# A change to a kernel

A Trainium2 kernel in Tile. Each change is traced through the code before it is run; then its result is given, and at the end why.

## The inputs

From the reference program:

~~~python
D_MODEL = 1024
BATCH = 1
SEQ = 256
DEPTH = 1
POOL_WIDTH = D_MODEL // 2
POOL_WINDOWS = (2, 4, 8, 16)
POOL_GROUPS = len(POOL_WINDOWS)
POOL_GROUP_DIM = POOL_WIDTH // POOL_GROUPS
HEAD_DIM = 64
ATTN_WIDTH = D_MODEL - POOL_WIDTH
ATTN_HEADS = ATTN_WIDTH // HEAD_DIM
MIX_WIDTH = POOL_WIDTH + ATTN_WIDTH
MOBA_BLOCK = 256
MOBA_TOPK = 3
Q_CHUNK = 128
ROPE_THETA = 10000.0
MEM_LEN = 256
XATTN_HEADS = 4
XATTN_HEAD_DIM = D_MODEL // XATTN_HEADS
D_FF = 2816
CONV_WIDTH = 3
EPS = 1e-6
GRID_W = 64
CTX_LEN = 256
N_HEADS = 6
QK_NOPE_DIM = 128
QK_ROPE_DIM = 64
V_HEAD_DIM = 128
Q_LORA_RANK = 384
KV_LORA_RANK = 256
MLA_WIDTH = N_HEADS * V_HEAD_DIM
FOURIER_GROUPS = 4
FOURIER_GROUP_DIM = 64
FOURIER_WIDTH = FOURIER_GROUPS * FOURIER_GROUP_DIM
MIX_WIDTH_2 = MLA_WIDTH + FOURIER_WIDTH
IN_PROJ_WIDTH = FOURIER_WIDTH + Q_LORA_RANK + KV_LORA_RANK + QK_ROPE_DIM
ROPE_BASE = 10000.0
Q_BLOCK = 128
N_EXPERTS = 32
TOP_K = 4
D_FF_2 = 1024
SWIGLU_LIMIT = 7.0
RMS_EPS = 1e-6
def setup_inputs(seed=0):
    out = dict(first_inputs(seed))
    for name, value in second_inputs(seed + 1).items():
        if name != "x":
            out[name + "_2"] = value
    return out
def setup_inputs(seed=0):
    import zlib
    import numpy as np
    out = dict(_drawn_inputs(seed))
    spreads = {}
    factors = {'q_norm_g': 2.785,
     'norm_xattn_g': 3.32,
     'xq_norm_g': 3.2,
     'conv_b': 4.195,
     'b_mod_2': 2.775,
     'norm_attn_pre_2': 3.139,
     'norm_attn_post_2': 3.244,
     'norm_ffn_post_2': 5.172,
     'norm_q_lat_2': 7.01,
     'norm_kv_lat_2': 5.187,
     'b_router_2': 3.148,
     'b_gate_2': 8.0,
     'b_up_2': 8.0,
     'b_down_2': 8.0}
    for name, (base, spread) in spreads.items():
        noise = np.random.default_rng([zlib.crc32(name.encode()), seed]).standard_normal(out[name].shape)
        drawn = base * np.exp(spread * noise) if base else spread * noise
        out[name] = __import__('jax').numpy.asarray(drawn.astype(out[name].dtype))
    for name, factor in factors.items():
        out[name] = (out[name] * factor).astype(out[name].dtype)
    return out
~~~

## The kernel

This version passes the check below. Parts that the changes do not touch are left out, as marked.

~~~python
from contextlib import ExitStack
import numpy as np
import concourse.bass as bass
import concourse.tile as tile
from concourse import mybir
from concourse._compat import with_exitstack
F32 = mybir.dt.float32
F32R = mybir.dt.float32r
BF16 = mybir.dt.bfloat16
I32 = mybir.dt.int32
U32 = mybir.dt.uint32
AF = mybir.ActivationFunctionType
# ... lines 13 to 17 left out
P = 128
T = 256
D = 1024
KD = D // P
DFF = 2816
NFF = DFF // P
NE = 32
SLOTS = 64
# ... lines 26 to 129 left out
for _k, _w in CHUNKS.items():
    CHUNK_AT[_k] = _o
# ... lines 132 to 138 stand in the diff
    flat = np.empty((WTOT,), np.float32)
    def put(key, a):
        a = np.ascontiguousarray(a).reshape(-1)
        assert a.size == P * CHUNKS[key], (key, a.shape)
        flat[CHUNK_AT[key]:CHUNK_AT[key] + a.size] = a
    def groups(name, w, order):
        v = w.reshape(2, 4, P, -1, 512)
        for g, src in enumerate(order):
            for h in range(2):
# ... lines 148 to 154 stand in the diff
    for j in range(4):
        c = np.arange(256 * j, 256 * j + 256)
        cols("w_out", i["w_out"][0], j, c)
        cols("w_xo", i["w_xo"][0], j, c)
    for j in range(NFF):
# ... lines 160 to 195 left out
class Program:
    def __init__(self):
        self.items = []
        self.filler = []
    def do(self, fn, *w):
        self.items.append((fn, w))
    def later(self, fn, *w):
        self.filler.append((fn, w))
    def fill(self, n):
        self.items += self.filler[:n]
        del self.filler[:n]
@with_exitstack
def network(ctx: ExitStack, tc: tile.TileContext, A, stage=99, dbg=None):
# ... lines 209 to 211 left out
    keep = ctx.enter_context(tc.tile_pool(name="keep", bufs=1, side="left"))
    small = ctx.enter_context(tc.tile_pool(name="small", bufs=2, side="left"))
    ring = [ctx.enter_context(tc.tile_pool(name="ringA", bufs=RING_A, side="left"))]
    def new(pool, shape, dt=F32, *, name, tag=None, bufs=None):
        kw = {}
        if bufs is not None:
            kw["bufs"] = bufs
        return pool.tile(shape, dt, name=name, tag=tag or name, **kw)
    pools = {}
    def open_pool(name, **kw):
        def fn():
            pools[name] = tc.alloc_tile_pool(name=name, bufs=2, reuse_waits="tile", **kw)
        return fn
    def close_pool(name):
        def fn():
            pools.pop(name).release()
        return fn
    def here(shape, dt=F32, **kw):
        return new(pools["stage"], shape, dt, **kw)
# ... lines 231 to 235 left out
    def V(name, j=0):
        return vec[:, VEC[name] + j:VEC[name] + j + 1]
    ident = C("ident", P)
# ... lines 239 to 257 left out
    def split(hi, lo, src, scale=None):
        if scale is None:
            nc.scalar.activation(hi, src, AF.Copy)
            nc.vector.tensor_tensor(lo, src, hi.bitcast(F32), op=ALU.subtract)
        else:
            nc.scalar.activation(hi, src, AF.Identity, scale=scale)
            nc.vector.scalar_tensor_tensor(lo, src, scale, hi.bitcast(F32), op0=ALU.mult, op1=ALU.subtract)
# ... lines 265 to 271 stand in the diff
    con["conA"] = new(keep, [P, NCON["conA"]], name="conA", tag="k8a")
    nc.scalar.dma_start(xT, A["xT"])
    nc.gpsimd.dma_start(vec, A["vec"])
    nc.gpsimd.dma_start(con["con"], A["con"])
    nc.gpsimd.dma_start(con["conA"], A["conA"])
    def bcast(name, n):
        t = new(keep, [P, n], name=name)
        nc.gpsimd.dma_start(t, bass.AP(tensor=A[name].tensor, offset=A[name].offset, ap=[[0, P], [1, n]]))
# ... lines 280 to 285 stand in the diff
    nc.gpsimd.memset(wf, 0.0)
    for g in range(4):
        o = 64 * (g % 2)
        nc.gpsimd.dma_start(wf[o:o + 64, g // 2, o:o + 64], A["w_fourier"][g])
    rows = new(keep, [P, 4, 512], name="rows", tag="k8b")
# ... lines 291 to 297 left out
    order = []
    where = {}
    def load_chunk(i):
        key = order[i]
# ... lines 302 to 305 left out
        W[key] = [w, None, None]
    def convert_chunk(i):
        key = order[i]
        if key[0][0] == "w_mod":
            return
        n = CHUNKS[key[0]]
        w = W[key][0]
        wh = new(pools["base"], [P, 2048], F32R, name="wh", bufs=HL)
        wl = new(pools["base"], [P, 2048], F32R, name="wl", bufs=HL)
        for o in range(0, n, 1024):
            e = min(n, o + 1024)
            split(wh[:, o:e], wl[:, o:e], w[:, o:e])
        W[key][1:] = [wh, wl]
    def emit():
        for n, (fn, w) in enumerate(prog.items):
            for key in w:
                where[key] = len(order)
# ... lines 323 to 337 stand in the diff
        nc.tensor.matmul(o, sl, mh, start=False, stop=stop, **kw)
    def mm_tok(o, ah, al, t, k, wh, wl, start, stop):
        a, b = ah[:, k, t * P:(t + 1) * P], al[:, k, t * P:(t + 1) * P]
        nc.tensor.matmul(o, a, wh, start=start, stop=False)
        nc.tensor.matmul(o, b, wh, start=False, stop=False)
        nc.tensor.matmul(o, a, wl, start=False, stop=stop)
    def groups(name, n_groups, acts, nk, n, ps_tag, done, width=512, how="do", tag=()):
        per = -(-nk // 2) if nk > 4 else nk
        def piece(g, h, halves):
# ... lines 347 to 363 stand in the diff
            for h in range(halves):
                yield piece(g, h, halves), g, h
    def tmp512(tag, bufs):
        return new(pools["base"], [P, 512], name=tag, bufs=bufs)
    def sumsq_col(src, name):
        acc = tmp512("sqacc", 1)
        for j in range(4):
            sq = tmp512("hsq", 3) if j else acc
            nc.scalar.activation(sq, src[:, 2 * j:2 * j + 2].rearrange("p a b -> p (a b)"), AF.Square)
            if j:
                nc.vector.tensor_tensor(acc, acc, sq, op=ALU.add)
        a2 = new(pools["base"], [P, T], name="sqsum", bufs=1)
# ... lines 376 to 382 stand in the diff
        nc.vector.tensor_copy(s, ps[:, 0:2])
        r0 = rms_scale(s, D, 2, name)
        r = new(keep, [P, 2], name="R_" + name)
# ... lines 386 to 397 stand in the diff
        h = new(pools["base"], [P, KD, T], F32R, name="ah")
        l = new(pools["base"], [P, KD, T], F32R, name="al")
        S[name] = (h, l)
# ... lines 401 to 406 left out
        ps = bank(tag)
# ... lines 408 to 410 left out
    def prep():
# ... lines 412 to 418 left out
        for i in range(2):
            for t in range(2):
                nc.vector.tensor_tensor(rope[:, i, t, 0], C("rope_c", 64, 64 * t), qkg[:, i], op=ALU.mult)
                for a in range(2):
                    nc.vector.tensor_tensor(rope[:, i, t, 1, 32 * a:32 * a + 32],
                                            C("rope_s", 32, 64 * t + 32 * a),
# ... lines 425 to 430 stand in the diff
        S["R0sq"] = r2
        prep()
    prog.do(open_pool("stage", side="right"))
    prog.do(lambda: start())
    def head_norm(ps, R, R2, t, nh, dh, dst):
# ... lines 436 to 440 left out
        nc.vector.tensor_scalar(a, s, R2[:, t:t + 1], 1.0 / dh, op0=ALU.mult, op1=ALU.mult)
        nc.vector.tensor_scalar(a, a, EPS, None, op0=ALU.add)
        y = rsqrt(a, nh, "h")
        nc.vector.tensor_scalar(y, y, R[:, t:t + 1], None, op0=ALU.mult)
# ... lines 445 to 460 stand in the diff
                                    rope[:, g, t, 1, 32 * a:32 * a + 32][:, None, :].to_broadcast([P, 8, 32]),
                                    op=ALU.mult)
        nc.vector.tensor_tensor(r3, r3, b, op=ALU.add)
        S["rot", g, t] = rot
    def in_trans(g):
        for t in range(2):
            ps = transposes(S.pop(("rot", g, t)), range(4))
            dst = (S["qT"], S["kT"])[g]
# ... lines 469 to 476 stand in the diff
        for i in range(2):
            hp = 2 * hq + i
            for j in range(2):
                r = slice(64 * j, 64 * j + 64)
                nc.tensor.matmul(bs[j][:, i * 256:i * 256 + W_], S["qT"][r, hp, t * P:(t + 1) * P],
# ... lines 482 to 516 left out
        ps = bank("a")
# ... lines 518 to 525 left out
                    nc.tensor.matmul(dst, S["v1"][:, kt, (2 * hp + j) * 64:(2 * hp + j) * 64 + 64], a,
                                     start=kt == 0, stop=kt == 1)
# ... lines 528 to 530 left out
    def pool_a(i):
        if i == 0:
            acts("mix1")
        ps = bank("m")
        for j in range(2):
            g = 2 * i + j
            for kt in range(2):
                nc.tensor.matmul(ps[:, j * 256 + kt * P:(j + 1) * 256], S["u1"][:, kt, g * P:(g + 1) * P],
                                 C("band", 256 - kt * P, g * 384 + kt * 256), start=kt == 0, stop=kt == 1)
        b = here([P, 2, T], name="pooled")
        nc.scalar.activation(b, ps.rearrange("p (a b) -> p a b", a=2), AF.Copy)
        S["pooled", i] = b
    def pool_b(i):
        b = S.pop(("pooled", i))
        ps = bank("m")
        h, l = S["mix1"]
        for j in range(2):
            g = 2 * i + j
            nc.tensor.matmul(ps[:, j * 256:(j + 1) * 256], S["poolw"][:, g], b[:, j], start=True, stop=True)
            split(h[:, g], l[:, g], ps[:, j * 256:(j + 1) * 256], V("pool_s", g))
    modT = new(keep, [P, 3, 16, 2], name="modT")
    def mod_step(r, k):
        def fn(w):
# ... lines 554 to 560 stand in the diff
                                 start=k == 0, stop=k == 7)
            if k == 7:
                m = tmp512("mrow", 2)
                nc.vector.tensor_tensor(m, ps, rows[:, r], op=ALU.add)
                S["mrow", r] = m
        return fn
    def mod_cols(r):
        m = S["mrow", r]
        ps = transposes(m, range(4))
# ... lines 570 to 603 left out
    def head_trans(key, g, dst, gname):
        dst = S[dst]
        for t in range(2):
            ps = transposes(S.pop((key, g, t)), range(4))
            p4 = ps.rearrange("p (h d t) -> p h d t", h=2, d=2)
            d4 = dst[:, 4 * g:4 * g + 4, t * P:(t + 1) * P].rearrange("p (h d) t -> p h d t", h=2)
            for dt in range(2):
                nc.scalar.activation(d4[:, :, dt], p4[:, :, dt], AF.Identity, scale=V(gname, dt))
# ... lines 612 to 631 stand in the diff
    prog.do(lambda: trans1(1, 0))
    prog.fill(1)
    prog.do(lambda: pv1(1))
    prog.do(close_pool("stage"))
    prog.do(open_pool("stage", side="right"))
    prog.do(lambda: mem_load())
    def add_out(name, key, src, nxt, gname, stat):
        def piece(j):
            def fn(w):
# ... lines 641 to 644 left out
                wh = w[1].rearrange("p (k n) -> p k n", k=KD)
                wl = w[2].rearrange("p (k n) -> p k n", k=KD)
                ps = bank("a")
                for i in range(2):
                    o = ps[:, i * 256:(i + 1) * 256]
# ... lines 650 to 660 stand in the diff
        acc = S[stat, "acc"]
        if j == 0:
            nc.scalar.activation(acc, xs, AF.Square)
        else:
            sq = tmp512("hsq", 3)
# ... lines 666 to 672 left out
    def end_stat(stat):
        acc = S.pop((stat, "acc"))
        a2 = new(pools["base"], [P, T], name="sqsum", bufs=1)
        nc.vector.tensor_tensor(a2, acc[:, :T], acc[:, T:], op=ALU.add)
        S[stat] = col_stat(a2, stat)
        r2 = new(keep, [P, 2], name=stat + "sq")
        nc.vector.tensor_tensor(r2, S[stat], S[stat], op=ALU.mult)
        S[stat + "sq"] = r2
# ... lines 681 to 683 left out
    def xq_done(g, t, ps):
        qn = here([P, 512], name="kn", bufs=4)
# ... lines 686 to 688 left out
        ps = bank("a")
# ... lines 690 to 702 left out
        ps = transposes(p.rearrange("p a b -> p (a b)"), range(4))
        nc.scalar.activation(S["ptx", g][:, :, :, t * P:(t + 1) * P],
                             ps.rearrange("p (a b t) -> p a b t", a=2, b=2), AF.Copy)
    def xpv(g):
# ... lines 707 to 710 left out
        for i in range(2):
# ... lines 712 to 718 left out
            split(h[:, 2 * hd:2 * hd + 2].rearrange("p a b -> p (a b)"),
                  l[:, 2 * hd:2 * hd + 2].rearrange("p a b -> p (a b)"), ps)
# ... lines 721 to 726 stand in the diff
    prog.do(xq[3][0], (("w_xq", 1, 1), 0))
    for fn, g, h in xm[:3]:
# ... lines 729 to 732 left out
    for fn, g, h in xm[3:5]:
# ... lines 734 to 742 left out
    prog.do(lambda: xscores(1, 0))
# ... lines 744 to 753 stand in the diff
    add_out("w_xo", "w_xo", "att2", "x2", "ffn_g", "R2")
    def ffn_start():
        S["Rb"] = rows_bcast(S["R2"], "R2")
        S["pads"] = []
        for i in range(2):
            pad = here([P, 2, T + 2], name="pad%d" % i, bufs=1)
            S["pads"].append(pad)
            nc.vector.memset(pad[:, :, 0:2], 0.0)
    def up(j):
        def fn(w):
            h, l = S["x2"]
            wh = w[1].rearrange("p (k n) -> p k n", k=KD)
            wl = w[2].rearrange("p (k n) -> p k n", k=KD)
            ps = bank("m")
            for i in range(2):
                for k in range(KD):
# ... lines 770 to 796 stand in the diff
                S["acc"] = [bank("a") for _ in range(4)]
            acc = S["acc"]
            wh = w[1].rearrange("p (k n) -> p k n", k=2)
# ... lines 800 to 833 stand in the diff
        h, l = acts(name)
        Rb = rows_bcast(R, name)
        for k in range(KD):
            tf = tmp512("hsq", 3)
            t, f = tf[:, :T], tf[:, T:]
            nc.vector.tensor_tensor(t, src[:, k], Rb, op=ALU.mult)
            nc.scalar.activation(f, t, AF.Identity, bias=modT[:, 0, k, s:s + 1], scale=A1[:, s, k:k + 1])
            split(h[:, k], l[:, k], f)
    def ctx_start():
# ... lines 843 to 850 stand in the diff
        nc.scalar.activation(sq[:, :n], ps[:, :n], AF.Square, accum_out=s)
        r = rms_scale(s, n, 1, name)
        y = here([P, n], name="lat%d" % n, bufs=2)
        nc.scalar.activation(y, ps[:, :n], AF.Identity, scale=r)
        return y
    def kv_done(side):
        def done(g, t, ps):
            S["kvl", side, t] = latent(ps, 256, t, "kv")
            kr = here([P, 2, 2, 32], name="kr")
            if side:
                for i in range(2):
                    nc.vector.tensor_copy(kr[:, i].rearrange("p a b -> p (a b)"), ps[:, 256:320])
            else:
                rotate(ps[:, 256:320].rearrange("p (h a b) -> p h a b", h=1, a=2), t, kr[:, 0:1], 1)
                nc.vector.tensor_copy(kr[:, 1], kr[:, 0])
            S["kr", side, t] = kr
        return done
    def rotate(src, t, dst, nh):
        co = C("ax_c", 32, 32 * t)[:, None, :].to_broadcast([P, nh, 32])
        si = C("ax_s", 32, 32 * t)[:, None, :].to_broadcast([P, nh, 32])
        tmp = tmp512("hsq", 3)[:, :64 * nh].rearrange("p (h a b) -> p h a b", h=nh, a=2)
# ... lines 872 to 874 left out
        nc.vector.tensor_tensor(tmp[:, :, 1], src[:, :, 0], si, op=ALU.mult)
# ... lines 876 to 883 stand in the diff
            for i in range(2):
                nc.tensor.transpose(ps[:, i * P:(i + 1) * P], y[:, i * P:(i + 1) * P], ident)
            nc.tensor.transpose(ps[:, 256:384], S.pop(("kr", side, t)).rearrange("p a b c -> p (a b c)"), ident)
            for i in range(2):
                split(h[:, i, t * P:(t + 1) * P], l[:, i, t * P:(t + 1) * P], ps[:, i * P:(i + 1) * P], V("kvl_g", i))
            nc.scalar.activation(S["krT"][:, side * 256 + t * P:side * 256 + (t + 1) * P], ps[:, 256:384], AF.Copy)
        S["kv", side] = (h, l)
    def kv_up_k(side):
        def fn(w):
            h, l = S["kv", side]
# ... lines 894 to 900 stand in the diff
                        mm3(ps[:, j * 256:(j + 1) * 256], wh[:, k, hd * P:(hd + 1) * P], wl[:, k, hd * P:(hd + 1) * P],
                            h[:, k], l[:, k], k == 0, k == 1)
                nc.scalar.activation(S["knT"][:, 2 * i:2 * i + 2, side * 256:side * 256 + 256],
                                     ps.rearrange("p (a b) -> p a b", a=2), AF.Copy)
        return fn
    def kv_up_v(side):
        def fn(w):
            h, l = S.pop(("kv", side))
            wh = w[1][:, :1536].rearrange("p (k n) -> p k n", k=2)
# ... lines 910 to 933 stand in the diff
    def q_done(g, t, ps):
        S["ql", t] = latent(ps, 384, t, "q")
    for fn, g, h in groups("in2_q", 1, "x3", KD, 384, "a", q_done):
        prog.do(fn, (("in2_q", h), 0))
    prog.do(lambda: kv_trans(0))
    def four_in(w):
        h, l = S["x3"]
        wh = w[1].rearrange("p (k n) -> p k n", k=KD)
        wl = w[2].rearrange("p (k n) -> p k n", k=KD)
# ... lines 943 to 959 left out
    def q_rope(w):
        h, l = S["q"]
        wh = w[1][:, :1152].rearrange("p (k n) -> p k n", k=3)
        wl = w[2][:, :1152].rearrange("p (k n) -> p k n", k=3)
# ... lines 964 to 970 left out
    def q_nope(i):
        def fn(w):
            h, l = S["q"]
            wh = w[1][:, :1152].rearrange("p (k n) -> p k n", k=3)
            wl = w[2][:, :1152].rearrange("p (k n) -> p k n", k=3)
            for j in range(3):
                ps = bank("a")
                for k in range(3):
                    mm3(ps[:, :256], wh[:, k, j * P:(j + 1) * P], wl[:, k, j * P:(j + 1) * P], h[:, k], l[:, k],
                        k == 0, k == 2)
                nc.scalar.activation(S["qnT"][:, 3 * i + j], ps[:, :256], AF.Copy)
# ... lines 982 to 991 left out
    def mscores(hp, t):
        bs = [bank("a"), bank("a")]
# ... lines 994 to 997 left out
            nc.tensor.matmul(bs[j], S["qrT"][r, hp, t * P:(t + 1) * P], S["krT"][r, :], start=False, stop=True)
# ... lines 999 to 1014 left out
    def mpv(hp):
        pt = [S.pop(("ptm", 2 * hp + j)) for j in range(2)]
        ps = bank("a")
        for j in range(2):
            hd = 2 * hp + j
            for kt in range(4):
                nc.tensor.matmul(ps[:, j * 256:(j + 1) * 256], S["v2"][:, kt, hd * P:(hd + 1) * P], pt[j][:, kt],
                                 start=kt == 0, stop=kt == 3)
        h, l = S["mix2"]
# ... lines 1024 to 1030 stand in the diff
        nc.scalar.activation(f, ps, AF.Copy)
# ... lines 1032 to 1038 stand in the diff
        nc.scalar.activation(g, ps[:, :T], AF.Copy)
# ... lines 1040 to 1046 stand in the diff
    def x3_tok(i):
        t, half = divmod(i, 2)
# ... lines 1049 to 1055 stand in the diff
    prog.do(close_pool("stage"))
    prog.do(open_pool("stage", side="right"))
# ... lines 1058 to 1093 left out
        nc.scalar.activation(sq, ps, AF.Square, accum_out=ssq[:, t, g:g + 1])
# ... lines 1095 to 1109 left out
    for fn, g, h in groups("w_out2", 2, "mix2", KD, 512, "a", mix_done):
# ... lines 1111 to 1116 left out
    nc.vector.scalar_tensor_tensor(A2, modT[:, 2, 0:8, 0], 1.0, vec[:, VEC["ffnpre_g"]:VEC["ffnpre_g"] + 8],
                                   op0=ALU.add, op1=ALU.mult)
    sh2 = modT[:, 1, 8:16, 0]
    mw = ctx.enter_context(tc.tile_pool(name="mw", bufs=2, side="right", reuse_waits="tile"))
    ring.append(ctx.enter_context(tc.tile_pool(name="ringB", bufs=RING_B, side="left", reuse_waits="tile")))
# ... lines 1122 to 1131 stand in the diff
    NB1, NB2 = RING_A, RING_B
    def load_to(n):
        while state["n"] < min(n, len(seq)):
# ... lines 1135 to 1148 left out
    G = new(mw, [P, 2, P], name="G", bufs=1)
# ... lines 1150 to 1155 left out
    for t in range(2):
        hT = new(mw, [P, KD, P], name="hT", tag="xs2")
        for half in range(2):
# ... lines 1159 to 1161 left out
            for k in range(4):
                j = 4 * half + k
                nc.scalar.activation(hT[:, j], ps[:, k * P:(k + 1) * P], AF.Identity, bias=sh2[:, j:j + 1],
                                     scale=A2[:, j:j + 1])
# ... lines 1166 to 1202 left out
    def init_y():
        gt = new(mw, [NE, T], name="gt", bufs=1)
        bdn = new(mw, [NE, D], name="bdn", tag="xs2")
        nc.gpsimd.dma_start(bdn, A["b_down"])
        ps = pbank("d", 2)
        for t in range(2):
            nc.tensor.transpose(ps[:, t * P:(t + 1) * P], G[:, t], ident)
        nc.scalar.activation(gt, ps[:NE, :T], AF.Copy)
        for t in range(2):
            for h in range(2):
                ps = pbank("y", 2)
                nc.tensor.matmul(ps, gt[:, t * P:(t + 1) * P], bdn[:, 512 * h:512 * h + 512], start=True, stop=True)
                nc.vector.tensor_copy(y[:, t, 512 * h:512 * h + 512], ps)
    def select(es, b):
        n = len(es)
        sel = new(mw, [P, 2, n, SLOTS], name="sel%d" % n)
# ... lines 1219 to 1222 left out
        xs = new(mw, [P, KD, n * SLOTS], name="xs%d" % n, bufs=n)
        per = 512 // (n * SLOTS)
        for q in range(KD // per):
            ps = pbank("y", 2)
            for i in range(per):
                j = q * per + i
                for t in range(2):
                    nc.tensor.matmul(ps[:, i * n * SLOTS:(i + 1) * n * SLOTS], xn[:, t, j * P:(j + 1) * P],
                                     sel[:, t].rearrange("p a b -> p (a b)"), start=t == 0, stop=t == 1)
            for i in range(per):
                j = q * per + i
# ... lines 1234 to 1249 stand in the diff
        for m in range(2):
            ps = pbank("g", 3)
# ... lines 1252 to 1262 left out
            if m == 0:
                g = new(mw, [P, 512], name="hg", tag="h", bufs=4)
                nc.vector.tensor_scalar(g, ps, 7.0, None, op0=ALU.min)
                s = new(mw, [P, 512], name="hs", tag="h", bufs=4)
                nc.scalar.activation(s, g, AF.Sigmoid, scale=1.702)
                nc.vector.tensor_tensor(g, g, s, op=ALU.mult)
        u = new(mw, [P, 512], name="hu", tag="h", bufs=4)
# ... lines 1270 to 1276 stand in the diff
            nc.tensor.transpose(ps[:, q * P:(q + 1) * P], a[:, q:512:4], ident)
        nc.scalar.activation(aT, ps.rearrange("p (a b) -> p a b", a=4), AF.Copy)
        po = pbank("d", 2)
        for c in range(4):
            w = chunk[e, 2, c]
# ... lines 1282 to 1323 stand in the diff
        r2 = rms_scale(s2, D, 1, "y")
        nc.vector.scalar_tensor_tensor(y[:, t], y[:, t], r2, gates[:, 1], op0=ALU.mult, op1=ALU.mult)
        nc.vector.tensor_tensor(y[:, t], y[:, t], x4[:, t], op=ALU.add)
# ... lines 1327 to 1356 left out
def kernel(**inputs):
# ... lines 1358 to 1362 left out
    A = {k: nc.dram_tensor(k + "_dram", v.shape, mybir.dt.from_np(v.dtype), kind="ExternalInput").ap()
         for k, v in arrays.items()}
    A["out"] = nc.dram_tensor("out_dram", (T, D), F32, kind="ExternalOutput").ap()
# ... lines 1366 to 1369 left out
~~~

## The check

Each version is built for the chip and then run in the instruction-level simulator with its race detector on. The run must end, and the outputs must be finite and agree with the reference within bounds. A version can fail by a data race, a semaphore race, a deadlock, NaN or inf, wrong values, a read of memory that it has not written, or a refusal by the build. The simulator fills memory that was never written with NaN and refuses most reads of bytes that still belong to an earlier tile. Tile gives a tile its slot at its first write; tiles of one tag take their slots in the order in which the code first writes them, while other ready work may be reordered; a deadlock over slots is found when the kernel is built.

## Change 1, to the kernel above

~~~diff
--- before.py
+++ after.py
@@ -132,7 +132,7 @@
     _o += P * _w
 WTOT = _o
 RING_A = 4
-RING_B = 11
+RING_B = 9
 HL = 2
 MOD_PERM = np.arange(D).reshape(P, KD).T.reshape(-1)
 def pack_weights(i):
@@ -148,7 +148,7 @@
                 put((name, g, h), v[h, :, :, src, :].transpose(1, 0, 2))
     def cols(name, w, j, c):
         put((name, j), w.reshape(KD, P, -1)[:, :, c].transpose(1, 0, 2))
-    groups("w_in", i["w_in"][0], (1, 2, 3, 0))
+    groups("w_in", i["w_in"][0], (1, 0, 2, 3))
     groups("w_xq", i["w_xq"][0], (0, 1))
     groups("w_xkv", i["w_xkv"][0], (0, 1, 2, 3))
     groups("w_out2", i["w_out_2"][0], (0, 1))
@@ -265,7 +265,7 @@
     open_pool("base", side="right")()
     open_pool("psum", space=bass.MemoryType.PSUM)()
     def bank(tag):
-        return new(pools["psum"], [P, 512], name="ps_" + tag, tag=tag, bufs={"a": 4, "m": 2, "f": 2}[tag])
+        return new(pools["psum"], [P, 512], name="ps_" + tag, tag=tag, bufs={"a": 4, "m": 2, "f": 1, "g": 1}[tag])
     prog = Program()
     S = {}
     W = {}
@@ -280,6 +280,11 @@
         return t
     qkg = bcast("qkg", 128).rearrange("p (a b) -> p a b", a=2)
     brt = bcast("b_router", NE)
+    wrt = new(keep, [P, KD, NE], name="wrt")
+    bexp = new(keep, [P, 512], name="bexp")
+    def late_loads():
+        nc.gpsimd.dma_start(wrt, A["w_router"])
+        nc.gpsimd.dma_start(bexp, A["b_exp"])
     cT = new(keep, [P, 8, 32], name="cT")
     nc.gpsimd.dma_start(cT, A["cT"])
     wf = new(keep, [P, 2, P], name="wf")
@@ -323,15 +328,22 @@
                 order.append(key)
         nl = nv = 0
         for fn, w in prog.items:
-            last = where[w[-1]] if w else None
-            if last is not None:
-                while nl < min(len(order), last + RING_A):
+            after = None
+            if w:
+                at = where[w[-1]]
+                while nl < min(len(order), at + RING_A):
                     load_chunk(nl)
                     nl += 1
-                while nv < min(len(order), last + HL):
+                while nv <= at:
                     convert_chunk(nv)
                     nv += 1
-            fn(*[W.pop(k) for k in w])
+            after = fn(*[W.pop(k) for k in w])
+            if w:
+                while nv < min(len(order), at + 1 + HL) and nv < nl:
+                    convert_chunk(nv)
+                    nv += 1
+            if callable(after):
+                after()
     def mm3(o, sh, sl, mh, ml, start, stop, **kw):
         nc.tensor.matmul(o, sh, mh, start=start, stop=False, **kw)
         nc.tensor.matmul(o, sh, ml, start=False, stop=False, **kw)
@@ -347,17 +359,18 @@
             def fn(w):
                 ah, al = S[acts]
                 if h == 0:
-                    S[name, g] = [bank(ps_tag), bank(ps_tag)]
+                    S[name, g] = [bank(ps_tag[0]), bank(ps_tag[-1])]
                 wh = w[1][:, :per * n].rearrange("p (k n) -> p k n", n=n)
                 wl = w[2][:, :per * n].rearrange("p (k n) -> p k n", n=n)
-                for k in range(per):
+                todo = [(k, t) for k in range(per) for t in range(2)]
+                if h == halves - 1:
+                    todo.sort(key=lambda x: x[1])
+                for k, t in todo:
                     kk = h * per + k
-                    for t in range(2):
-                        mm_tok(S[name, g][t][:, :n], ah, al, t, kk, wh[:, k], wl[:, k], kk == 0, kk == nk - 1)
+                    mm_tok(S[name, g][t][:, :n], ah, al, t, kk, wh[:, k], wl[:, k], kk == 0, kk == nk - 1)
                 if h == halves - 1:
-                    for t in range(2):
-                        done(g, t, S[name, g][t])
-                    del S[name, g]
+                    bs = S.pop((name, g))
+                    return lambda: [done(g, t, bs[t]) for t in range(2)]
             return fn
         halves = nk // per
         for g in range(n_groups):
@@ -376,7 +389,7 @@
         nc.vector.tensor_tensor(a2, acc[:, :T], acc[:, T:], op=ALU.add)
         return col_stat(a2, name)
     def col_stat(acc, name):
-        ps = bank("m")
+        ps = bank("f")
         for t in range(2):
             nc.tensor.matmul(ps[:, t:t + 1], acc[:, t * P:(t + 1) * P], C("ones", 1), start=True, stop=True)
         s = new(small, [P, 2], name="cs_s")
@@ -386,12 +399,12 @@
         nc.vector.tensor_copy(r, r0)
         return r
     def rows_bcast(r, name):
-        ps = bank("m")
+        ps = bank("f")
         for t in range(2):
             rb = new(pools["base"], [P, P], name="rb")
             nc.vector.tensor_scalar(rb, C("ones", P), r[:, t:t + 1], None, op0=ALU.mult)
             nc.tensor.matmul(ps[:, t * P:(t + 1) * P], rb, ident, start=True, stop=True)
-        b = here([P, T], name="Rb", bufs=1)
+        b = here([P, T], name="Rb_" + name, bufs=1)
         nc.scalar.activation(b, ps[:, :T], AF.Copy)
         return b
     def acts(name):
@@ -425,6 +438,7 @@
                                             qkg[:, i, 32 - 32 * a:64 - 32 * a], op=ALU.mult)
     def start():
         split_in("x", xT, "mix_g")
+    def start_stat():
         S["R0"] = sumsq_col(xT, "x0")
         r2 = new(keep, [P, 2], name="R0sq")
         nc.vector.tensor_tensor(r2, S["R0"], S["R0"], op=ALU.mult)
@@ -445,16 +459,17 @@
         nc.vector.tensor_tensor(dst.rearrange("p (h d) -> p h d", h=nh), ps.rearrange("p (h d) -> p h d", h=nh),
                                 y[:, :, None].to_broadcast([P, nh, dh]), op=ALU.mult)
     def in_done(g, t, ps):
-        if g >= 2:
-            nc.scalar.activation((S["v1"], S["u1"])[g - 2][:, t], ps, AF.Identity, scale=S["R0"][:, t:t + 1])
+        if g in (1, 3):
+            nc.scalar.activation(S["u1" if g == 1 else "v1"][:, t], ps, AF.Identity, scale=S["R0"][:, t:t + 1])
             return
+        g //= 2
         rope = S["rope"]
-        qn = here([P, 512], name="qn")
+        qn = here([P, 512], name="qn", bufs=1)
         head_norm(ps, S["R0"], S["R0sq"], t, 8, 64, qn)
         q3 = qn.rearrange("p (h d) -> p h d", h=8)
         rot = here([P, 512], name="rot", bufs=4)
         r3 = rot.rearrange("p (h d) -> p h d", h=8)
-        b = here([P, 8, 64], name="rotb")
+        b = here([P, 8, 64], name="rotb", bufs=1)
         nc.vector.tensor_tensor(r3, q3, rope[:, g, t, 0][:, None, :].to_broadcast([P, 8, 64]), op=ALU.mult)
         for a in range(2):
             nc.vector.tensor_tensor(b[:, :, 32 * a:32 * a + 32], q3[:, :, 32 - 32 * a:64 - 32 * a],
@@ -469,8 +484,16 @@
             nc.scalar.activation(dst[:, :, t * P:(t + 1) * P], ps.rearrange("p (a b) -> p a b", a=4), AF.Copy)
     for fn, g, h in groups("w_in", 4, "x", KD, 512, "a", in_done):
         prog.do(fn, (("w_in", g, h), 0))
-        if h == 0 and g >= 2:
-            prog.do(lambda g=g: in_trans(g - 2))
+        if g == 0 and h == 0:
+            prog.do(lambda: start_stat())
+        if g == 2 and h == 0:
+            prog.do(lambda: in_trans(0))
+            prog.do(lambda: pool_a(0))
+        if g == 3 and h == 0:
+            prog.do(lambda: pool_a(1))
+            prog.do(lambda: pool_b(0))
+    prog.do(lambda: pool_b(1))
+    prog.do(lambda: in_trans(1))
     def scores1(hq, t):
         W_ = P * (t + 1)
         bs = [bank("a"), bank("a")]
@@ -554,7 +577,7 @@
             if r == 0 and k == 0:
                 nc.scalar.activation(cT, cT, AF.Silu)
             if k == 0:
-                S["mod"] = bank("f")
+                S["mod"] = bank("g")
             ps = S["mod"]
             for g in range(4):
                 nc.tensor.matmul(ps[32 * g:32 * g + 32, :], cT[:, k, :], w[0][:, 512 * g:512 * g + 512],
@@ -612,20 +635,16 @@
     for r in range(3):
         for k in range(8):
             prog.later(mod_step(r, k), (("w_mod", r, k), 0))
-            if r and k == 2:
-                prog.later(lambda r=r: mod_cols(r - 1))
+            if r == 2 and k == 2:
+                prog.later(lambda: mod_cols(1))
     prog.later(lambda: mod_cols(2))
     prog.do(lambda: scores1(0, 1))
     prog.do(lambda: scores1(0, 0))
-    prog.do(lambda: pool_a(0))
-    prog.do(lambda: pool_a(1))
-    prog.fill(2)
+    prog.fill(3)
     prog.do(lambda: trans1(0, 1))
     prog.do(lambda: scores1(1, 1))
     prog.do(lambda: trans1(0, 0))
     prog.do(lambda: scores1(1, 0))
-    prog.do(lambda: pool_b(0))
-    prog.do(lambda: pool_b(1))
     prog.do(lambda: pv1(0))
     prog.fill(1)
     prog.do(lambda: trans1(1, 1))
@@ -650,11 +669,10 @@
                     for k in range(KD):
                         mm3(o, wh[:, k, i * P:(i + 1) * P], wl[:, k, i * P:(i + 1) * P], h[:, k], l[:, k],
                             k == 0, k == KD - 1)
-                residual(ps, j, nxt, gname, stat)
+                return lambda: residual(ps, j, nxt, gname, stat)
             return fn
         for j in range(4):
             prog.do(piece(j), ((key, j), 0))
-        prog.do(lambda: end_stat(stat))
     def residual(ps, j, nxt, gname, stat):
         xs = xT[:, 2 * j:2 * j + 2].rearrange("p a b -> p (a b)")
         nc.vector.tensor_tensor(xs, xs, ps, op=ALU.add)
@@ -721,6 +739,7 @@
     xq = list(groups("w_xq", 2, "x1", KD, 512, "a", xq_done))
     xm = list(groups("w_xkv", 4, "mem", KD, 512, "a", mem_done))
     prog.do(xq[0][0], (("w_xq", 0, 0), 0))
+    prog.do(lambda: end_stat("R1"))
     prog.do(lambda: mem_start())
     prog.do(xq[1][0], (("w_xq", 0, 1), 0))
     prog.do(xq[2][0], (("w_xq", 1, 0), 0))
@@ -744,10 +763,10 @@
     prog.do(xm[7][0], (("w_xkv", 3, 1), 0))
     prog.do(lambda: xscores(1, 1))
     prog.do(lambda: xpv(0))
-    prog.fill(4)
+    prog.fill(2)
     prog.do(lambda: xtrans(1, 0))
     prog.do(lambda: xtrans(1, 1))
-    prog.fill(2)
+    prog.fill(1)
     prog.do(lambda: xpv(1))
     prog.do(close_pool("stage"))
     prog.do(open_pool("stage", side="right"))
@@ -770,27 +789,32 @@
                     mm3(ps[:, i * 256:(i + 1) * 256], wh[:, k, i * P:(i + 1) * P], wl[:, k, i * P:(i + 1) * P],
                         h[:, k], l[:, k], k == 0, k == KD - 1)
             if j == 0:
-                ffn_start()
-            u = S["pads"][j % 2]
-            nc.vector.tensor_tensor(u[:, :, 2:], ps.rearrange("p (a b) -> p a b", a=2),
-                                    S["Rb"][:, None, :].to_broadcast([P, 2, T]), op=ALU.mult)
-            c = here([P, 2, T], name="cv")
-            for i in range(2):
-                n = j + NFF * i
-                nc.scalar.activation(c[:, i], u[:, i, 2:], AF.Identity, bias=V("cb", n), scale=V("cw2", n))
-                nc.vector.scalar_tensor_tensor(c[:, i], u[:, i, 1:T + 1], V("cw1", n), c[:, i],
-                                               op0=ALU.mult, op1=ALU.add)
-                nc.vector.scalar_tensor_tensor(c[:, i], u[:, i, 0:T], V("cw0", n), c[:, i],
-                                               op0=ALU.mult, op1=ALU.add)
-            sg = here([P, T], name="sg")
-            nc.scalar.activation(sg, c[:, 0], AF.Silu)
-            a = here([P, T], name="ga")
-            nc.vector.tensor_tensor(a, sg, c[:, 1], op=ALU.mult)
-            gh = here([P, T], F32R, name="gh", bufs=4)
-            gl = here([P, T], F32R, name="gl", bufs=4)
-            split(gh, gl, a)
-            S["g", j] = (gh, gl)
+                S["up0"] = ps
+                return lambda: end_stat("R2")
+            if j == 1:
+                return lambda: (ffn_start(), up_done(0, S.pop("up0")), up_done(1, ps))
+            return lambda: up_done(j, ps)
         return fn
+    def up_done(j, ps):
+        u = S["pads"][j % 2]
+        nc.vector.tensor_tensor(u[:, :, 2:], ps.rearrange("p (a b) -> p a b", a=2),
+                                S["Rb"][:, None, :].to_broadcast([P, 2, T]), op=ALU.mult)
+        c = here([P, 2, T], name="cv")
+        for i in range(2):
+            n = j + NFF * i
+            nc.scalar.activation(c[:, i], u[:, i, 2:], AF.Identity, bias=V("cb", n), scale=V("cw2", n))
+            nc.vector.scalar_tensor_tensor(c[:, i], u[:, i, 1:T + 1], V("cw1", n), c[:, i],
+                                           op0=ALU.mult, op1=ALU.add)
+            nc.vector.scalar_tensor_tensor(c[:, i], u[:, i, 0:T], V("cw0", n), c[:, i],
+                                           op0=ALU.mult, op1=ALU.add)
+        sg = here([P, T], name="sg")
+        nc.scalar.activation(sg, c[:, 0], AF.Silu)
+        a = here([P, T], name="ga")
+        nc.vector.tensor_tensor(a, sg, c[:, 1], op=ALU.mult)
+        gh = here([P, T], F32R, name="gh", bufs=4)
+        gl = here([P, T], F32R, name="gl", bufs=4)
+        split(gh, gl, a)
+        S["g", j] = (gh, gl)
     def down(j):
         def fn(w):
             if j == 0:
@@ -800,34 +824,27 @@
             wl = w[2].rearrange("p (k n) -> p k n", k=2)
             lastj = j == NFF // 2 - 1
             gs = [S.pop(("g", 2 * j + kk)) for kk in range(2)]
-            if lastj:
-                S["R3", "acc"] = tmp512("sqacc", 1)
             loop = [(kk, n) for kk in range(2) for n in range(8)]
             if lastj:
-                loop = [(kk, n) for n in range(8) for kk in range(2)]
+                loop.sort(key=lambda x: x[1])
+                S["R3", "acc"] = tmp512("sqacc", 1)
             for kk, n in loop:
                 mm3(acc[n // 2][:, (n % 2) * 256:(n % 2) * 256 + 256], wh[:, kk, n * P:(n + 1) * P],
                     wl[:, kk, n * P:(n + 1) * P], gs[kk][0], gs[kk][1],
                     j == 0 and kk == 0 and n % 2 == 0, lastj and kk == 1, skip_group_check=True)
-                if lastj and kk == 1 and n % 2:
-                    residual(acc[n // 2], n // 2, None, None, "R3")
+            if lastj:
+                return lambda: [residual(acc[n], n, None, None, "R3") for n in range(4)]
         return fn
-    for j in range(NFF):
-        prog.do(up(j), (("w_up", j), 0))
-        if j >= 2 and j % 2 == 0:
-            prog.do(down(j // 2 - 1), (("w_down", j // 2 - 1), 0))
-    prog.do(down(NFF // 2 - 1), (("w_down", NFF // 2 - 1), 0))
     A1 = new(keep, [P, 2, 8], name="A1")
     def ctx_load():
+        S["ctxT"] = here([P, KD, T], name="ctxT", bufs=1)
+        nc.gpsimd.dma_start(S["ctxT"], A["ctxT"])
+    def mla_new():
         con["conM"] = new(keep, [P, NCON["conM"]], name="conM", tag="k8a")
         nc.gpsimd.dma_start(con["conM"], A["conM"])
-        S["ctxT"] = here([P, KD, T], name="ctxT", bufs=1)
-        nc.gpsimd.dma_start(S["ctxT"], A["ctxT"])
-        mla = pools["mla"]
-        S["knT"] = new(mla, [P, 6, 512], name="knT", bufs=1)
-        S["krT"] = new(mla, [P, 512], name="krT", bufs=1)
-        S["v2"] = new(mla, [P, 4, 768], name="v2", bufs=1)
-        S["qrT"] = new(mla, [P, 3, T], name="qrT", bufs=1)
+        S["knT"] = new(pools["mla"], [P, 6, 512], name="knT", bufs=1)
+        S["v2"] = new(pools["mla"], [P, 4, 768], name="v2", bufs=1)
+        S["qrT"] = new(pools["mla"], [P, 3, T], name="qrT", bufs=1)
         qu = new(keep, [P, 8, T], name="qu", tag="k8b")
         S["qnT"], S["u2"] = qu[:, 0:6], qu[:, 6:8]
     def modulated(name, src, R, s):
@@ -843,8 +860,9 @@
         for s in range(2):
             nc.vector.scalar_tensor_tensor(A1[:, s], modT[:, 0, 8:16, s], 1.0, vec[:, VEC["pre_g"]:VEC["pre_g"] + 8],
                                            op0=ALU.add, op1=ALU.mult)
-        R = sumsq_col(S["ctxT"], "ctx")
-        modulated("ctx", S.pop("ctxT"), R, 1)
+        modulated("ctx", S.pop("ctxT"), S["Rc"], 1)
+    def ctx_stat():
+        S["Rc"] = sumsq_col(S["ctxT"], "ctx")
     def latent(ps, n, t, name):
         sq = tmp512("hsq", 3)
         s = new(small, [P, 1], name="lat_s")
@@ -876,8 +894,13 @@
         nc.vector.tensor_tensor(dst[:, :, 0], dst[:, :, 0], tmp[:, :, 0], op=ALU.subtract)
         nc.vector.tensor_tensor(dst[:, :, 1], dst[:, :, 1], tmp[:, :, 1], op=ALU.add)
     def kv_trans(side):
-        h = here([P, 2, T], F32R, name="kvh", bufs=1)
-        l = here([P, 2, T], F32R, name="kvl", bufs=1)
+        if side:
+            h = new(keep, [P, 2, T], F32R, name="kvh")
+            l = new(keep, [P, 2, T], F32R, name="kvl")
+            S["krT"] = new(keep, [P, 512], name="krT")
+        else:
+            h = here([P, 2, T], F32R, name="kvh", bufs=1)
+            l = here([P, 2, T], F32R, name="kvl", bufs=1)
         for t in range(2):
             ps = bank("f" if side else "m")
             y = S.pop(("kvl", side, t))
@@ -894,7 +917,7 @@
             wh = w[1][:, :1536].rearrange("p (k n) -> p k n", k=2)
             wl = w[2][:, :1536].rearrange("p (k n) -> p k n", k=2)
             for i in range(3):
-                ps = bank("f" if side else "a")
+                ps = bank("a")
                 for j in range(2):
                     hd = 2 * i + j
                     for k in range(2):
@@ -910,24 +933,43 @@
             wl = w[2][:, :1536].rearrange("p (k n) -> p k n", k=2)
             for t in range(2):
                 for c in range(2):
-                    ps = bank("f" if side else "a")
+                    ps = bank("a")
                     for k in range(2):
                         mm_tok(ps[:, :384], h, l, t, k, wh[:, k, c * 384:(c + 1) * 384],
                                wl[:, k, c * 384:(c + 1) * 384], k == 0, k == 1)
                     nc.scalar.activation(S["v2"][:, 2 * side + t, c * 384:(c + 1) * 384], ps[:, :384], AF.Copy)
         return fn
+    later = prog.filler
+    assert later[0][1][0][0] == ("w_mod", 1, 0)
+    n0 = 0
+    rest = later[n0:]
+    del later[n0:]
+    prog.later(lambda: mod_cols(0))
+    prog.later(lambda: ctx_stat())
     prog.later(lambda: ctx_start())
-    for fn, g, h in groups("in2_kv", 1, "ctx", KD, 320, "f", kv_done(1)):
+    for fn, g, h in groups("in2_kv", 1, "ctx", KD, 320, "fg", kv_done(1)):
         prog.later(fn, (("in2_kv", h), 1))
     prog.later(lambda: kv_trans(1))
-    prog.later(kv_up_k(1), (("kv_up", 0), 1))
-    prog.later(kv_up_v(1), (("kv_up", 1), 1))
+    later += rest
+    prog.do(lambda: ctx_load())
+    prog.do(late_loads)
+    for j in range(NFF):
+        prog.do(up(j), (("w_up", j), 0))
+        prog.fill(1)
+        if j >= 2 and j % 2 == 0:
+            prog.do(down(j // 2 - 1), (("w_down", j // 2 - 1), 0))
+        if j > 2:
+            prog.fill(1)
+    prog.fill(len(later) - 2)
+    prog.do(down(NFF // 2 - 1), (("w_down", NFF // 2 - 1), 0))
+    prog.fill(len(later))
+    prog.do(lambda: end_stat("R3"))
     prog.do(close_pool("stage"))
     prog.do(open_pool("mla", side="right"))
     prog.do(open_pool("stage", side="right"))
-    prog.do(lambda: ctx_load())
-    prog.do(lambda: end_stat("R3"))
-    prog.fill(len(prog.filler))
+    prog.do(lambda: mla_new())
+    prog.do(kv_up_k(1), (("kv_up", 0), 1))
+    prog.do(kv_up_v(1), (("kv_up", 1), 1))
     prog.do(lambda: modulated("x3", xT, S["R3"], 0))
     for fn, g, h in groups("in2_kv", 1, "x3", KD, 320, "a", kv_done(0)):
         prog.do(fn, (("in2_kv", h), 0))
@@ -1024,7 +1066,7 @@
         split(h[:, 2 * hp:2 * hp + 2].rearrange("p a b -> p (a b)"),
               l[:, 2 * hp:2 * hp + 2].rearrange("p a b -> p (a b)"), ps)
     def four_a(i):
-        ps = bank("f")
+        ps = bank("fg"[i])
         for kt in range(2):
             nc.tensor.matmul(ps, S["u2"][:, kt, i * P:(i + 1) * P], C("dft", 512, 512 * kt), start=kt == 0, stop=kt == 1)
         f = here([P, 512], name="fa")
@@ -1032,7 +1074,7 @@
         S["fa", i] = f
     def four_b(i):
         f = S.pop(("fa", i))
-        ps = bank("f")
+        ps = bank("fg"[i])
         nc.tensor.matmul(ps[:, :T], C("cc", P), f[:, :T], start=True, stop=False)
         nc.tensor.matmul(ps[:, :T], C("sc", P), f[:, T:], start=False, stop=True)
         g = here([P, T], name="fb", bufs=1)
@@ -1040,7 +1082,7 @@
         S["fb", i] = g
     def four_c(i):
         g = S.pop(("fb", i))
-        ps = bank("f")
+        ps = bank("fg"[i])
         nc.tensor.matmul(ps[:, :T], wf[:, i], g, start=True, stop=True)
         h, l = S["mix2"]
         split(h[:, 6 + i], l[:, 6 + i], ps[:, :T])
@@ -1049,7 +1091,7 @@
         if i == 0:
             S["x4"] = new(keep, [P, 2, D], name="x4", tag="k8a")
         x3 = S["x4"]
-        ps = bank("f")
+        ps = bank("fg"[i % 2])
         for k in range(4):
             nc.tensor.transpose(ps[:, k * P:(k + 1) * P], xT[:, 4 * half + k, t * P:(t + 1) * P], ident)
         nc.vector.tensor_copy(x3[:, t, 512 * half:512 * half + 512], ps)
@@ -1122,10 +1164,6 @@
     pm = ctx.enter_context(tc.tile_pool(name="pm", bufs=1, space=bass.MemoryType.PSUM, reuse_waits="tile"))
     def pbank(tag, bufs, cols=512):
         return new(pm, [P, cols], name="p_" + tag, tag=tag, bufs=bufs)
-    wrt = new(mw, [P, KD, NE], name="wrt", bufs=1)
-    nc.gpsimd.dma_start(wrt, A["w_router"])
-    bexp = new(mw, [P, 512], name="bexp", bufs=1)
-    nc.gpsimd.dma_start(bexp, A["b_exp"])
     seq = [(e, m, c) for e in range(NE) for m in range(3) for c in range(4)]
     chunk = {}
     state = {"n": 0}
@@ -1234,16 +1272,19 @@
                 nc.scalar.activation(xs[:, j], ps[:, i * n * SLOTS:(i + 1) * n * SLOTS], AF.Identity,
                                      bias=sh2[:, j:j + 1], scale=A2[:, j:j + 1])
         return sel, xs
-    def spread(sel, i, e):
-        gp = new(mw, [P, 2, 2, SLOTS], name="gp")
-        for t in range(2):
-            nc.vector.tensor_scalar(gp[:, t], sel[:, t, i][:, None, :].to_broadcast([P, 2, SLOTS]),
-                                    G[:, t, e:e + 1], None, op0=ALU.mult)
-        ps = pbank("t", 1)
-        for t in range(2):
-            nc.tensor.transpose(ps[:, t * P:(t + 1) * P], gp[:, t].rearrange("p a b -> p (a b)"), ident)
-        gt = new(mw, [P, T], name="gpt")
-        nc.vector.tensor_copy(gt, ps[:, :T])
+    def spread(sel, es, tag):
+        gt = new(mw, [P, 2, T], name=tag, bufs=2 if tag == "gpt" else 1)
+        n = len(es)
+        for o in range(2 if n == 2 else 1):
+            gp = new(mw, [P, 2, 2, SLOTS], name="gp")
+            for t in range(2):
+                for h in range(2):
+                    i = (h + o) % n
+                    nc.vector.tensor_scalar(gp[:, t, h], sel[:, t, i], G[:, t, es[i]:es[i] + 1], None, op0=ALU.mult)
+            ps = pbank("t", 1)
+            for t in range(2):
+                nc.tensor.transpose(ps[:, t * P:(t + 1) * P], gp[:, t].rearrange("p a b -> p (a b)"), ident)
+            nc.vector.tensor_copy(gt[:, o], ps[:, :T])
         return gt
     def hidden(e, xs, i):
         res = []
@@ -1270,7 +1311,7 @@
         nc.vector.tensor_scalar(u, res[1], 7.0, -7.0, op0=ALU.min, op1=ALU.max)
         nc.vector.scalar_tensor_tensor(g, u, 1.0, g, op0=ALU.add, op1=ALU.mult)
         return g
-    def project(e, a):
+    def project(e, a, swap=0):
         ps = pbank("t", 1)
         aT = new(mw, [P, 4, P], name="aT")
         for q in range(4):
@@ -1282,42 +1323,60 @@
             for jj in range(2):
                 s = aT[:, 2 * (c % 2) + jj, 64 * (c // 2):64 * (c // 2) + 64]
                 for h in range(2):
-                    nc.tensor.matmul(po[64 * h:64 * h + 64, :], s, w[:, jj, 512 * h:512 * h + 512],
+                    o = 512 * (h ^ swap)
+                    nc.tensor.matmul(po[64 * h:64 * h + 64, :], s, w[:, jj, o:o + 512],
                                      start=c == 0 and jj == 0, stop=c == 3 and jj == 1)
-        z = new(mw, [P, 512], name="z")
-        nc.scalar.activation(z, po, AF.Copy)
-        return z
-    def scatter(z, gt):
+        return po
+    def add_y(gt, z):
         for t in range(2):
-            pair = [pbank("y", 2), pbank("y", 2)]
+            for h in range(2):
+                ps = pbank("y", 2)
+                nc.tensor.matmul(ps, gt[:, h, t * P:(t + 1) * P], z[:, h], start=True, stop=True)
+                c = slice(512 * h, 512 * h + 512)
+                nc.vector.tensor_tensor(y[:, t, c], y[:, t, c], ps, op=ALU.add)
+    def extra(e, b):
+        sel, xs = select([e], b)
+        gt = spread(sel, [e], "gx")
+        a = hidden(e, xs, 0)
+        z = new(mw, [P, 512], name="zx", bufs=1)
+        nc.scalar.activation(z, project(e, a), AF.Copy)
+        for t in range(2):
             for h in range(2):
                 r = slice(64 * h, 64 * h + 64)
-                nc.tensor.matmul(pair[h], gt[r, t * P:(t + 1) * P], z[r, :], start=True, stop=True)
-            for h in range(2):
+                ps = pbank("y", 2)
+                nc.tensor.matmul(ps, gt[r, 0, t * P:(t + 1) * P], z[r, :], start=True, stop=True)
                 c = slice(512 * h, 512 * h + 512)
-                nc.vector.tensor_tensor(y[:, t, c], y[:, t, c], pair[h], op=ALU.add)
-    def extra(e, b):
-        sel, xs = select([e], b)
-        gt = spread(sel, 0, e)
-        scatter(project(e, hidden(e, xs, 0)), gt)
+                nc.vector.tensor_tensor(y[:, t, c], y[:, t, c], ps, op=ALU.add)
     pair = select([0, 1], 0)
-    init_y()
     waiting = None
     for e in range(NE):
-        load_to((e + 1) * 12 + NB1 + NB2 - 12)
+        load_to(e * 12 + NB1 + NB2)
+        odd = e % 2
         sel, xs = pair
-        a = hidden(e, xs, e % 2)
-        if waiting is not None:
-            scatter(*waiting)
-        gt = spread(sel, e % 2, e)
-        if e % 2 == 1 and e + 1 < NE:
+        a = hidden(e, xs, odd)
+        if e == 0:
+            init_y()
+        if not odd:
+            if waiting is not None:
+                add_y(*waiting)
+            z = new(mw, [P, 2, 512], name="z")
+            gt = spread(sel, [e, e + 1], "gpt")
+        elif e + 1 < NE:
             pair = select([e + 1, e + 2], 0)
-        waiting = (project(e, a), gt)
+        po = project(e, a, odd)
+        for h in range(2):
+            r = slice(64 * h, 64 * h + 64)
+            nc.scalar.activation(z[r, h ^ odd], po[r, :], AF.Copy)
+        waiting = (gt, z)
         c = nc.values_load(cnt[0:1, e:e + 1], engines=[PE, ACT, DVE], min_val=0, max_val=T,
                            skip_runtime_bounds_check_because="a count of the tokens")
         with tc.If(c > SLOTS):
             extra(e, 1)
-    scatter(*waiting)
+            with tc.If(c > 2 * SLOTS):
+                extra(e, 2)
+                with tc.If(c > 3 * SLOTS):
+                    extra(e, 3)
+    add_y(*waiting)
     for t in range(2):
         s2 = new(small, [P, 1], name="lat_s")
         nc.scalar.activation(xn[:, t], y[:, t], AF.Square, accum_out=s2)
~~~

### Trace

1. Hunks in order.
 - RING_B goes from 11 to 9. The `w_in` pack order becomes (1,0,2,3). PSUM tags become a4, m2, f1, g1.
 - `wrt` and `bexp` move from `mw` to `keep`, filled by `late_loads`.
 - `emit` converts chunks after the item and then runs a returned closure. `groups` accepts two-letter tags, sorts its last half by t and returns `done`.
 - `col_stat` and `rows_bcast` use bank f; Rb gets a name per use. `start_stat` is split off, `in_done` is renumbered, pool items move, and `mod_step` uses bank g.
 - The fill counts change. `residual`, `end_stat` and `up_done` are delayed.
 - The context work moves into the FFN loop; side-1 `kvh`, `kvl` and `krT` go to `keep`; `kv_up_*(1)` uses bank a.
 - Fourier banks alternate f and g.
 - MoE: `spread`, `project`, `add_y` and `extra` are reworked, `init_y` moves, and Ifs are nested.

2. `emit`. At chunk `at`, loads reach at+3 (`nl < at + RING_A`), which are four ring slots. `while nv <= at` guarantees that `wh` and `wl` exist before `fn`. Afterwards `nv < at+1+HL` converts at+1 and at+2. Does at+2 overwrite the operand of `at`? There are two `wh` slots, and at+2 takes the one of `at`, but the matmuls of `fn(at)` are already traced, so the split waits for them. A `w_mod` chunk returns early and stays in the ring for `w[0]`. The delayed closure never holds weights. No cycle appears: conversions wait on PE work whose banks are freed by closures emitted earlier.

3. `w_in`. The new order maps g0 to source 1, g1 to source 0, g2 to source 2, g3 to source 3. The old code mapped q, k, v, u to sources 1, 2, 3, 0. `in_done` sends g1 to `u1` and g3 to `v1`, and `g //= 2` gives 0 and 1 for q and k. These agree. R0, R0sq and `rope` come from `start_stat`, placed after piece (0,0); their first reader is the closure of (0,1). `pool_a(0)` follows (2,0), after `u1` was written by (1,1). `in_trans(0)` needs `rot` of g0, which is present; `in_trans(1)` comes after g3. `pooled` has two buffers for i=0 and 1. One buffer for `qn` and one for `rotb` only serialise t=0 and t=1.

4. Sorting `todo` by t keeps k order inside each bank, so `kk == 0` stays first and `kk == nk-1` last. Two tokens go to two banks; nothing shares a zero region.

5. Fillers. The list starts with 8 steps of r=0. Printed fills before the FFN are 3+1+1+2+1 = 8, so the `assert` on ("w_mod",1,0) holds if the omitted lines contain no fill. The index chain `later[0][1][0][0]` reaches the chunk name correctly. `S["mrow",0]` therefore exists when `mod_cols(0)` runs, and bank g is free.

6. FFN loop. The list holds 6 context items and 18 others, 24 in all.
 - j=0: `up(0)` keeps an m bank; its closure is `end_stat("R2")`; filler `mod_cols(0)`.
 - j=1: `up(1)`, then `ffn_start`, `up_done(0)`, `up_done(1)`; filler `ctx_stat`.
 - j=2: `ctx_start`, then `down(0)` takes all four a banks until the end.
 - j=3: both `in2_kv` pieces, back to back, in banks f and g.
 - j=4: `kv_trans(1)` in f, then w_mod(1,0) in g.
 - The list empties at j=13. Then `fill(len(later) - 2)` is `fill(-2)` on an empty list, which does nothing.

7. Can a bank deadlock here? `up0` holds one m bank while `up(1)` needs the other; `ffn_start` uses f, so `up_done(0)` can run. The f tag is used by R2, Rb_R2, ctx and Rb_ctx one after another. The default tag of `transposes`, used by `mod_cols`, is left out. With m a slot remains: slots come from a free pool, and the transpose frees its own. During j=2 to 21 the visible fillers use only f and g, and `kv_up_k(1)` and `kv_up_v(1)`, now on a, run after the last residuals. No printed line makes a cycle.

8. Lifetimes. `sqacc` has one buffer: R1 ends before `mem_start`, R2 ends at j=0 before `ctx_stat` at j=1, and R3 begins in the last `down`. "ah" and "al" have two slots: x2 and ctx coexist, with att2 already read; x3 follows the last `up`. `A1` needs modT row 0, written at j=0 and read at j=2. `ctxT` is loaded before the loop into the open stage. The side-1 `kvh`, `kvl` and `krT` outlive `close_pool("stage")` because they are in `keep`. `rows` is last read in `mod_cols(2)`, before `qu` with tag k8b is written.

9. Space in the MoE phase. `keep` grows by wrt 1 KiB, bexp 2, kvh 2, kvl 2, krT 2, together 9 KiB. `mw` gains z +4, gpt +2, gx 2 and zx 2, and loses 3, net +7. Two ring tiles of 2 x 1024 fp32 return 16 KiB. The balance is 16 - 16 = 0. In the MLA phase `ctxT` (8 KiB) and `krT` leave the right side, offsetting `keep`. Totals for the earlier stages cannot be formed.

10. MoE algebra. `spread` gives gt[:,0] rows [even; odd] and gt[:,1] rows [odd; even]. For even e, po half h holds output columns h and goes to z[half h, h]. For odd e, `512 * (h ^ swap)` puts columns h^1 in half h, stored at z[half h, h^1]. So z[:,0] is [even; odd] for columns 0 to 511, and z[:,1] is [odd; even] for columns 512 to 1023. Both match gt. Could `add_y` read an unwritten quarter of z? Even e writes (0,0) and (1,1); odd e writes (0,1) and (1,0); all four are filled before the `add_y` at e=2, and the last call follows e=31.

11. `init_y` at e=0 precedes the first `extra` and first `add_y`. bdn takes the second xs2 slot while pair 0 holds the first. With one expert `spread` writes only gt[:,0], and `extra` reads only index 0. `load_to(12e+13)` matches 4+9 slots; chunk 12e+12 reuses the slot of 12e-1, the previous expert's last. PSUM is d2, y2, g3, t1 = 8 banks. The two row tiles in `extra` write separate y tiles; by the Trainium skill's PSUM page different row tiles are not able to access the same PSUM bank at the same time. Nested Ifs reuse the loaded count; the slot-offset lines of `select` are left out.

12. Fourier. `"fg"[i]` covers i=0 and 1, and `x3_tok` uses i % 2. By then the modulation has finished with g.

13. Forecast. No fault follows from the printed lines. The riskiest new access is `add_y` reading all of z across two experts, closed by `nc.scalar.activation(z[r, h ^ odd], po[r, :], AF.Copy)` running for both parities. What remains is the unseen transpose tag and SBUF room in the early stages. A pass is the likely result.

Verdict before the run: it passes the check (chance of passing: 76 in 100).

### Result

The version passed the check.

## Why change 1 passed

A near version deadlocked:

~~~text
DeadlockException: Deadlock detected!
Tile ps_g_2772 (needed by I-2776, InstMatmult from kernel.py::353) is waiting for a slot of tag 'g' of pool 'psum' (bufs=1); all of that tag's slots are held by ps_g_1944.
Tile wh_2797 (needed by I-2799, InstActivation from kernel.py::260) is waiting for a slot of tag 'wh' (without tag= or offset=, a tile's tag is its name) of pool 'base' (bufs=2); all of that tag's slots are held by wh_2690, wh_2747.
Tile w_2965 (needed by I-2966, InstDMACopy from kernel.py::310) is waiting for a slot of tag 'w' (without tag= or offset=, a tile's tag is its name) of pool 'ringA' (bufs=4); all of that tag's slots are held by w_2696, w_2769, w_2803, w_2877.
[cut]
~~~

From that version to this one:

~~~diff
--- before.py
+++ after.py
@@ -641,5 +641,5 @@
     prog.do(lambda: scores1(0, 1))
     prog.do(lambda: scores1(0, 0))
-    prog.fill(4)
+    prog.fill(3)
     prog.do(lambda: trans1(0, 1))
     prog.do(lambda: scores1(1, 1))
@@ -647,5 +647,5 @@
     prog.do(lambda: scores1(1, 0))
     prog.do(lambda: pv1(0))
-    prog.fill(2)
+    prog.fill(1)
     prog.do(lambda: trans1(1, 1))
     prog.do(lambda: trans1(1, 0))
@@ -764,8 +764,8 @@
     prog.do(lambda: xscores(1, 1))
     prog.do(lambda: xpv(0))
-    prog.fill(4)
+    prog.fill(2)
     prog.do(lambda: xtrans(1, 0))
     prog.do(lambda: xtrans(1, 1))
-    prog.fill(2)
+    prog.fill(1)
     prog.do(lambda: xpv(1))
     prog.do(close_pool("stage"))
@@ -941,6 +941,6 @@
         return fn
     later = prog.filler
-    n0 = [i for i, x in enumerate(later) if x[1] and x[1][0][0] == ("w_mod", 0, 7)][0] + 1 if any(
-        x[1] and x[1][0][0] == ("w_mod", 0, 7) for x in later) else 0
+    assert later[0][1][0][0] == ("w_mod", 1, 0)
+    n0 = 0
     rest = later[n0:]
     del later[n0:]
~~~

The easiest place to break was bank `g`, with `bufs` of 1. `mod_step` takes it at `if k == 0:` and stores it in `S["mod"]`; its last reader is the `mrow` addition under `if k == 7:`. The context items, spliced in front of `rest`, take the same bank through `groups("in2_kv", 1, "ctx", KD, 320, "fg", kv_done(1))`.

The rule comes from the code and the message: a single slot must not be requested between k=0 and k=7 of a row. The printed fills are now 3+1+1+2+1 = 8, exactly row 0, and `assert later[0][1][0][0] == ("w_mod", 1, 0)` enforces this. So `g` is free at the splice, and row 1 opens it only after both `in2_kv` pieces.

The near version filled 4+2+1+4+2 = 13: row 0 plus k=0 to 4 of row 1. Its search for `("w_mod", 0, 7)` in the remaining list then found nothing, so `n0` was 0 and the context went ahead of k=5 to 7. Tag `g` is new in this change, so the diff prints all its users. Before the context only `mod_step` takes it and row 0 has finished, so `ps_g_1944` is row 1's open bank. It blocks `ps_g_2772`, the first context piece's second bank, needed by I-2776 at line 353, which the hunk numbers place at the first matmul of `mm_tok`. The steps that would release it stand behind that, with `wh_2797` and `w_2965` waiting for full `wh` and ring slots. Tile found this while building, so no program existed.

On a chip. No chip run of this version is shown, and a pass in the simulator leaves that open.

The trace in hindsight. The forecast was right. Step 5 decided it, by counting 8 fills and concluding "bank g is free"; step 6 then placed both `in2_kv` pieces before w_mod(1,0). Recounted, 8 fills, 6+18 = 24 list items, emptiness at j=13 and the 9 and 7 KiB growths all hold. 

Step 5's condition on left-out fills is closed by the printed `assert`. Step 7 guessed the tag of `transposes`; the pass settles that no slot deadlock follows, not which tag it is. The pass also settles the SBUF room left open in steps 9 and 13, and that the left-out lines of `select` caused no failure in this run. Step 13 named `add_y` as the riskiest access, while the near version broke at bank `g`.

To carry over. When new work is spliced into a filler list and shares a one-slot PSUM tag with a multi-step accumulation, count the fills before the splice and check that it falls after the step whose result frees the slot.
